# A change to a kernel

A Trainium2 kernel in raw Bass. Each change is traced through the code before it is run; then its result is given, and at the end why.

## The inputs

From the reference program:

~~~python
D_MODEL = 2048
BATCH = 1
SEQ = 256
DEPTH = 1
HEAD_DIM = 128
GRID_W = 64
Q_BLOCK = 128
EPS = 1e-6
A_HEADS = D_MODEL // (2 * HEAD_DIM)
A_KV_HEADS = A_HEADS // 4
A_GROUP = A_HEADS // A_KV_HEADS
A_ROPE_THETA = 10000.0
AXIAL_DIM = HEAD_DIM // 2
B_VDIM = 2 * HEAD_DIM
B_HEADS = D_MODEL // (2 * B_VDIM)
PARTIAL_ROPE_DIM = HEAD_DIM // 4
PARTIAL_ROPE_THETA = 500000.0
A_Q = A_HEADS * HEAD_DIM
A_KV = A_KV_HEADS * HEAD_DIM
B_QK = B_HEADS * 2 * HEAD_DIM
B_V = B_HEADS * B_VDIM
D_IN = A_Q + 2 * A_KV + 2 * B_QK + B_V
D_MIX = A_Q + B_V
D_FF = 5632
DEPTH_2 = 2
CTX_LEN = 256
POOL_WIDTH = D_MODEL // 4
CONV_WIDTH = D_MODEL // 4
NA_WIDTH = D_MODEL - POOL_WIDTH - CONV_WIDTH
MIX_WIDTH = POOL_WIDTH + NA_WIDTH + CONV_WIDTH
POOL_WINDOWS = (2, 4, 8, 16)
POOL_GROUP = POOL_WIDTH // len(POOL_WINDOWS)
NA_HEAD_DIM = 64
NA_HEADS = NA_WIDTH // NA_HEAD_DIM
NA_KH = 8
NA_KW = 16
ROPE_THETA = 10000.0
CONV_K = 31
NORM_EPS = 1e-6
LN_EPS = 1e-5
OFF_A_V = 0
def setup_inputs(seed=0):
    out = dict(first_inputs(seed))
    for name, value in second_inputs(seed + 1).items():
        if name != "x":
            out[name + "_2"] = value
    return out
def setup_inputs(seed=0):
    import zlib
    import numpy as np
    out = dict(_drawn_inputs(seed))
    spreads = {}
    factors = {'ffn1_norm': 5.081,
     'mix_norm': 3.025,
     'a_q_norm': 8.0,
     'a_k_norm': 8.0,
     'b_q_norm': 4.934,
     'b_k_norm': 4.578,
     'b_subln': 5.887,
     'ffn2_norm': 8.0,
     'out_norm': 2.875,
     'ctx_2': 2.794,
     'b_mod_2': 8.0,
     'norm_g_2': 8.0,
     'pool_scale_2': 4.243,
     'na_rpb_2': 24.703,
     'conv_dw_b_2': 57.762,
     'conv_ln_g_2': 42.021,
     'conv_ln_b_2': 64.0,
     'conv_pw_b_2': 60.247,
     'final_norm_g_2': 21.201}
    for name, (base, spread) in spreads.items():
        noise = np.random.default_rng([zlib.crc32(name.encode()), seed]).standard_normal(out[name].shape)
        drawn = base * np.exp(spread * noise) if base else spread * noise
        out[name] = __import__('jax').numpy.asarray(drawn.astype(out[name].dtype))
    for name, factor in factors.items():
        out[name] = (out[name] * factor).astype(out[name].dtype)
    return out
~~~

## The kernel

This version passes the check below. Parts that the changes do not touch are left out, as marked.

~~~python
from contextlib import ExitStack
import numpy as np
import concourse.bass as bass
from concourse import mybir
F32 = mybir.dt.float32
F32R = mybir.dt.float32r
ACT = mybir.ActivationFunctionType
ALU = mybir.AluOpType
AX = mybir.AxisListType.X
P = 128
D = 2048
KT = D // P
L = 256
# ... lines 14 to 18 left out
HD = 128
A_HEADS, B_HEADS = 8, 4
SCALE = HD ** -0.5
LAMBDA_INIT = 0.2
NA_H, NA_D = 16, 64
GRID = 64
RPB_R, RPB_C = 15, 31
# ... lines 26 to 30 left out
LOOK = 2
RING = 4
KH = D // 2
MODS = 96
def rope_tables():
    t = np.arange(L, dtype=np.float32)
    rows, cols = np.floor(t / GRID).astype(np.float32), (t % GRID).astype(np.float32)
# ... lines 38 to 48 left out
def pool_matrices():
    m = np.zeros((len(POOLS), L, L), np.float32)
    for g, w in enumerate(POOLS):
        for t in range(L):
            lo, hi = max(t - w // 2, 0), min(t + (w - w // 2) - 1, L - 1)
# ... lines 54 to 56 left out
def bias_rows(rpb):
    q, k = np.arange(GRID)[:, None], np.arange(GRID)[None, :]
    first = np.clip(q - 8, 0, GRID - 16)
    cols = np.clip(k - q + RPB_C // 2, 0, RPB_C - 1)
    rows = np.arange(6)[None, :] + 5 - np.arange(2)[:, None]
    b = rpb[:, :, rows[:, None, :, None], cols[None, :, None, :]]
# ... lines 63 to 66 left out
        self.pieces, self.taken, self.groups, self.fulls, self.turns = pieces, taken, groups, fulls, turns
def build(nc, a, out, xs_dram):
    ctx = ExitStack()
    with ctx:
        sem_names = """raw0 raw1 raw2 raw3 hi_made lo_made pieces_used acc_done acc_taken tp_done tg_full tg_hi
# ... lines 72 to 81 stand in the diff
        def at(name, offset, shape, dt=F32):
            top[0] = max(top[0], base + offset + 4 * int(np.prod(shape[1:])))
            return nc.alloc_sbuf_tensor_at(name, shape, dt, offset=base + offset)
        K1 = 1024
        raw = at("raw", 0, [P, RING, 2 * CH])
        hi = at("hi", 16 * K1, [P, RING, CH], F32R)
        lo = at("lo", 24 * K1, [P, RING, CH], F32R)
        H = 32 * K1
        Q = 96 * K1
# ... lines 91 to 118 left out
        hT = [at("hT_hi", H, [P, KT, 2 * L], F32R), at("hT_lo", H + 32 * K1, [P, KT, 2 * L], F32R)]
        x4 = at("x4", Q, [P, 4, D])
        tm2 = at("tm2", Q + 32 * K1, [P, 2, CH])
        tm3 = at("tm3", Q + 40 * K1, [P, CH])
        sdg = at("sdg", Q + 100 * K1, [P, 4, P])
# ... lines 124 to 129 stand in the diff
        psc = at("psc", Q + 50 * K1, [P, CH])
        pdT = at("pdT", Q + 52 * K1, [P, 4, 2 * L])
        gatb = at("gatb", Q + 48 * K1, [P, 2, D])
# ... lines 133 to 141 left out
        pr = at("pr", H + 8 * K1, [P, 4, CH])
# ... lines 143 to 157 left out
        ident = keep("ident", [P, P])
# ... lines 159 to 178 left out
        mx = keep("mx", [P, 2, 2])
        nm4 = keep("nm4", [P, 4, 2])
        sm4 = keep("sm4", [P, 4, 2])
        rr4 = keep("rr4", [P, 4, 2])
# ... lines 183 to 191 left out
        acc = [ctx.enter_context(nc.psum_tensor(f"acc{i}", [P, CH], F32)) for i in range(4)]
# ... lines 193 to 195 left out
        phases = {}
        total = [0, 0, 0, 0, 0]
        def phase(name, pieces, taken, groups, fulls=0, turns=None):
            phases[name] = Phase(*total)
            for k, n in enumerate((pieces, taken, groups, fulls, groups if turns is None else turns)):
# ... lines 201 to 210 left out
        phase("at1", 0, 0, B_HEADS)
        phase("o1", 4 * 16, 8, 0)
        phase("n3", 0, 0, 8)
# ... lines 214 to 220 stand in the diff
            phase(f"n4{ly}", 0, 0, 32 if ly else 16, 32 if ly else 16, 0)
            phase(f"ca{ly}", 5 * 16, 5 * NT[ly], 0)
            for nm_, _, n, nt in SEGS[ly]:
                phase(f"s{ly}{nm_}", n * 16, n * nt, 0)
            phase(f"mx{ly}", 0, 0, 16, 0, 8)
# ... lines 226 to 232 left out
        TG = ((1, 0, 0, 0), (1, 1, 2, 1), (0, 0, 8, 0), (2, 0, 4, 1), (2, 1, 6, 0), (3, 0, 18, 1), (3, 1, 20, 0),
# ... lines 234 to 249 left out
        def o_done_at(eng, ph, n, t):
            if t == 0:
                eng.wait_ge(S["acc_done"], ph.done + n + 1)
            else:
                eng.wait_ge(S["pieces_used"], ph.pieces + O_END[n])
# ... lines 255 to 261 left out
        def wait(eng, name, value):
            if not isinstance(value, int) or value > 0:
                eng.wait_ge(S[name], value)
# ... lines 265 to 267 left out
        def kt_of(n):
            u, half = spot(n)
            return 2 * u + half
        def gate_at(nt, c, j):
            at_ = ((0, 8), (0, 9), (1, 3), (1, 4), (1, 7), (1, 8), (2, 3), (2, 4)) if nt == 4 else \
                ((0, 8), (1, 3), (2, 3), (3, 3))
            return [at_.index((c, j))] if (c, j) in at_ else []
        def strip_of(nt, i):
            return (i % 2, i // 2) if nt == 4 else (0, i)
        def o_bank(nt, k):
# ... lines 278 to 287 stand in the diff
        def x_kt(p):
            return p if p < 4 else p // 2 + 2 if p % 2 == 0 and p <= 26 else None
        def pool_places(ly):
# ... lines 291 to 302 left out
        def hi_piece(act, g):
            u, half = spot(g)
            if half == 0:
                act.wait_ge(S[f"raw{u % RING}"], 16 * (u // RING + 1))
            wait(act, "pieces_used", g + 1 - RING)
            act.activation(hi[:, g % RING, :], raw_piece(g), ACT.Copy).then_inc(S["hi_made"], 1)
        def lo_piece(dve, g):
            dve.wait_ge(S["hi_made"], g + 1)
            dve.tensor_tensor(lo[:, g % RING, :], raw_piece(g), hi[:, g % RING, :].bitcast(F32),
                              ALU.subtract).then_inc(S["lo_made"], 1)
# ... lines 313 to 319 left out
        def chunk_pieces(pe, src, nt, p0, kts, bank, free, after=None, before=None, apart=False, between=None):
            def high_product(j, t):
                if j == 0:
                    free(t)
                kt = kt_of(j)
                mm_high(pe, bank[t][:], src(0, kt, t), src(1, kt, t), (p0 + j) % RING, j == 0)
            def low_product(j, t):
                last = mm_low(pe, bank[t][:], src(0, kt_of(j), t), (p0 + j) % RING, j == kts - 1)
                if j == kts - 1 and t < nt - 1:
                    last.then_inc(S["acc_done"], 1)
                if t == nt - 1:
                    last.then_inc(S["pieces_used"], 1)
# ... lines 332 to 364 left out
        def bank_done(eng, ph, nt, c, t, kts=16):
            if t < nt - 1:
                eng.wait_ge(S["acc_done"], ph.done + (nt - 1) * c + t + 1)
            else:
                eng.wait_ge(S["pieces_used"], ph.pieces + kts * (c + 1))
# ... lines 370 to 410 left out
        def mod_load(eng, n):
            wait(eng, "mod_done", n - 1)
            ly, m = divmod(n, MODS)
            cols = slice(m // 2 * P, (m // 2 + 1) * P)
            eng.dma_start(mw[:, n % 2], a["wmt"][ly, cols, m % 2 * KH:(m % 2 + 1) * KH])\
               .then_inc(S[mod_landed(n)[0]], 16)
        block = ctx.enter_context(nc.Block())
        @block.sync
        def _(sp):
# ... lines 420 to 459 left out
            for ly in range(2):
# ... lines 461 to 483 left out
                last = phases[f"mx{ly}"]
# ... lines 485 to 498 left out
        def _(act):
# ... lines 500 to 643 left out
            def at1_side(s):
# ... lines 645 to 659 left out
                for g in now(T_AT, s - 5):
                    act.wait_ge(S["tq_done"], g + 1)
                    c0 = TG[g][2]
# ... lines 663 to 780 left out
            for ly in range(2):
                nt = NT[ly]
                z_side = (ca0_side, ca1_side)[ly]
                def ca_side(c, j, ly=ly, nt=nt, z_side=z_side):
                    z_side(c, j)
                    ph = phases[f"ca{ly}"]
                    if c in (2, 4) and 5 <= j < 5 + nt:
                        act.wait_ge(S["acc_taken"], ph.taken + c * nt)
                        t = j - 5
                        if c == 2:
                            act.activation(ca[:, 1, t], ca[:, 1, t], ACT.Sigmoid).then_inc(S["sig_made"], 1)
                        else:
                            act.activation(ca[:, 4, t], ca[:, 4, t], ACT.Silu).then_inc(S["ag_made"], 1)
                    if c == 3 and j in (2, 3, 8, 9):
                        k = (2, 3, 8, 9).index(j)
                        if k == 0:
                            act.wait_ge(S["pad_made"], 2 * (ly + 1))
                        act.wait_ge(S["yt_done"], 4 * ly + k + 1)
                        act.activation(yT[:, k, 0:nt // 2, PAD:PAD + L],
                                       tp[k % 2][:, 0:nt * P].rearrange("p (s n) -> p s n", n=L),
                                       ACT.Copy).then_inc(S["yt_taken"], 1)
                    if (c, j) in pool_places(ly)[1]:
                        g = pool_places(ly)[1].index((c, j))
                        act.wait_ge(S["pl_done"], 4 * ly + g + 1)
                        act.activation(pdT[:, g, 0:nt * P], cg[g % 2][:, 0:nt * P], ACT.Copy).then_inc(S["pl_taken"], 1)
                for n in range(LOOK):
                    z_side(0, n)
                stream(phases[f"ca{ly}"].pieces, 5, after=ca_side)
                def gate_c(c, j, ly=ly, nt=nt):
# ... lines 810 to 821 stand in the diff
                    k = (4 if ly else 0) + t
                    act.wait_ge(S["cz_done"], k + 1)
                    if t >= 2:
                        act.wait_ge(S["pw_done"], k - 1)
                    for c in range(4):
                        ins = act.activation(sT[:, t % 2, c * P:(c + 1) * P], cg[t % 2][:, c * P:(c + 1) * P], ACT.Silu,
# ... lines 828 to 830 left out
                def take_k(p):
                    act.wait_ge(S["cg_done"], cgs + 2 * p + 2)
                    act.activation(Tk[p % 2][:], cg[1][:], ACT.Copy).then_inc(S["cg_taken"], 1)
                def na_exp(u):
                    s = u % 4
                    act.wait_ge(S["m_ready"], 16 + u0 + u + 1)
                    if kinds[u % U][1] < 2:
                        act.activation(pr[:, s], pr[:, s], ACT.Exp, bias=nm4[:, s, 0:1], scale=-1.0,
                                       accum_out=sm4[:, s, 0:1]).then_inc(S["p_made"], 1)
                    else:
                        for t in range(2):
                            cols = slice(t * L, (t + 1) * L)
                            ins = act.activation(pr[:, s, cols], pr[:, s, cols], ACT.Exp, bias=nm4[:, s, t:t + 1], scale=-1.0,
                                                 accum_out=sm4[:, s, t:t + 1])
                        ins.then_inc(S["p_made"], 1)
                def na_pt(u):
                    act.wait_ge(S["pt_done"], u0 + u + 1)
                    act.wait_ge(S["o_done"], 12 + v0 + max(u // 2 - 1, 0))
                    act.activation(pt[:, u % 4], tp[u % 2][:], ACT.Copy).then_inc(S["pt_taken"], 1)
# ... lines 850 to 859 left out
                G = U // 2
# ... lines 861 to 865 left out
                if G == 2:
                    take_k(1)
                na_groups(step, nt)
                units += 8 * U
                cgs += 16
                def o_hi(n, ly=ly, nt=nt):
                    ph, dst = phases[f"mx{ly}"], hT[0][:, kt_of(n), 0:nt * P]
                    if n in O_TURNED:
                        k = O_TURNED.index(n)
                        act.wait_ge(S["tp_done"], ph.turns + k + 1)
# ... lines 876 to 882 stand in the diff
                    for i in gate_at(nt, c, j - 6):
                        who, k = strip_of(nt, i)
                        act.wait_ge(S["gs_done"], 8 * ly + i + 1)
                        act.activation(gatb[:, who, k * CH:(k + 1) * CH], cg[i % 2][:], ACT.Copy).then_inc(S["gs_taken"], 1)
# ... lines 887 to 911 left out
            act.wait_ge(S["rs_made"], norms[0])
            act.wait_ge(S["w_made"], x_w[0] + 8)
            act.activation(x4[:, 0], x4[:, 0], ACT.Copy, scale=zs[:, 0:1]).then_inc(S["y_made"], 1)
            act.wait_ge(S["y_made"], 1)
# ... lines 916 to 918 left out
        def _(dve):
# ... lines 920 to 924 left out
                dve.tensor_tensor(dst, src, dst_hi, ALU.subtract).then_inc(S["tg_lo"], 1)
# ... lines 926 to 965 left out
            def z_full(ph, src, n, streams):
                f0 = ph.fulls + later(streams)
                wait(dve, "tg_lo", ph.groups - ph.fulls + f0 + n - 1)
                cols = slice(streams[0] * L, (streams[-1] + 1) * L)
                dve.tensor_tensor(tm2[:, n % 2, cols], src[:, kt_of(n), cols], cg[int(streams == (1,))][:, cols], ALU.mult)\
                   .then_inc(S["tg_full"], 1)
            def z_lo(ph, n, streams):
                kt = kt_of(n)
                dve.wait_ge(S["tg_hi"], ph.groups + later(streams) + n + 1)
                for who in streams:
                    cols = slice(who * L, (who + 1) * L)
# ... lines 977 to 980 left out
            def mod_part(n):
# ... lines 982 to 986 left out
                dst = modp[:, m % 2, ly * (MODS // 2) + m // 2]
# ... lines 988 to 991 left out
            def gate_up(ph, gates, ly, extra):
                def u_lo(c, f):
                    cols = slice(4 * c + 2 * f, 4 * c + 2 * f + 2)
# ... lines 995 to 1092 left out
            def proj_take(pos, t):
                if t == 0 and 3 <= pos <= 6:
                    dve.wait_ge(S["tq_done"], (2, 5, 7, 9)[pos - 3])
                dst = kav[:, t] if pos == 0 else qkc[:, (pos - 1) % 2, t] if pos < 7 else vd[:, t, (pos - 7) * CH:(pos - 6) * CH]
# ... lines 1097 to 1100 left out
            def axial_tables(k):
                g = gbc[:, k].rearrange("p (b s n) -> p b s n", b=2, s=2)
                dve.tensor_tensor(tA[:, k, 0], ropa[:, 0], both_tiles(gbc[:, k], HD), ALU.mult)
                for t in range(2):
                    dst, sn = (v.rearrange("p (b s n) -> p b s n", b=2, s=2) for v in (tA[:, k, 1, t], ropa[:, 1, t]))
# ... lines 1106 to 1143 left out
            def k_scaled(pos, t):
                nh, c0 = (2, 0) if pos == 0 else (4, 4 * pos - 2)
# ... lines 1146 to 1180 left out
                dve.tensor_copy(ob[:, h], tp[1][:].rearrange("p (t n) -> p t n", n=L)).then_inc(S["o_taken"], 1)
# ... lines 1182 to 1271 left out
                dve.tensor_tensor(xv, acc[2 * (c % 2) + t][:], xv, ALU.add).then_inc(S["acc_taken"], 1)
# ... lines 1273 to 1294 left out
                dve.tensor_tensor(v, v, gain, ALU.mult).then_inc(S["w_made"], 1)
# ... lines 1296 to 1317 left out
                dve.tensor_tensor(cst[:, t], x1[:, t, 3 * CH:D], ogc[:], ALU.mult).then_inc(S["w_made"], 1)
# ... lines 1319 to 1356 left out
                    dve.tensor_tensor(tm3[:], acc[3][:], gatb[:, 1, 3 * CH:D], ALU.mult).then_inc(S["tmp_made"], 1)
                    dve.wait_ge(S["tmp_made"], 16)
                    xv = x4[:, 3, 3 * CH:D]
                    dve.tensor_tensor(xv, tm3[:], xv, ALU.add).then_inc(S["acc_taken"], 1)
# ... lines 1361 to 1375 left out
            for ly in range(2):
# ... lines 1377 to 1380 left out
                    dve.tensor_copy(ca[:, CA[i][1], t], acc[first_bank(nt, i) + t][:]).then_inc(S["acc_taken"], 1)
                z_side = (ca0_side, ca1_side)[ly]
                def ca_side(c, j, ly=ly, nt=nt, z_side=z_side):
# ... lines 1384 to 1387 left out
                        dve.tensor_tensor(ca[:, 0, t], ca[:, 0, t], ca[:, 1, t], ALU.mult).then_inc(S["glu_made"], 1)
# ... lines 1389 to 1392 left out
                    if c == 4 and j in ((9, 10, 14, 15) if ly == 0 else (14, 15)):
# ... lines 1394 to 1397 left out
                        dve.wait_ge(S["ag_made"], 4 * ly + t + 1)
                        link(dve.tensor_tensor(ya[:, t], cg[t % 2][:], psc[:], ALU.mult))
                        dve.tensor_tensor(ya[:, t], ya[:, t], ca[:, 4, t], ALU.mult).then_inc(S["py_taken"], 1)
# ... lines 1401 to 1403 left out
                dve.wait_ge(S["yt_taken"], 4 * ly + 4)
                ns_ = nt // 2
                def rope(c, j, ly=ly):
                    p, r = divmod(16 * c + j - LOOK, 4)
                    xv = qkvg[:, 0:2, 0:2, p * P:(p + 1) * P]
                    if r == 0:
                        dve.wait_ge(S["na_in"], 32 * (ly + 1))
                        wait(dve, "st_dve", 8 * ly + p)
# ... lines 1412 to 1421 left out
                    else:
                        dve.wait_ge(S["rot_made"], 3 * (8 * ly + p + 1))
                        dve.tensor_tensor(xv, rot[:, 0], rot[:, 1], ALU.add).then_inc(S["st_dve"], 1)
                for nm_, c0, n_, snt in SEGS[ly]:
                    def tap(i, s, c0=c0):
                        j = i + c0
                        dve.wait_ge(S["conv_step"], j * 16 + (132 * ly + s + 1))
                        c, kk = s % 4, s // 4
                        yv = yT[:, c, 0:ns_, bass.ds(j * 4 + kk, L)]
# ... lines 1431 to 1436 stand in the diff
                    stream(phases[f"s{ly}{nm_}"], n_, snt, take4, extra=tap, after=rope if nm_ == "v" else None)
                for t in range(nt):
                    dve.wait_ge(S["cf_done"], (4 if ly else 0) + t + 1)
                    link(dve.bn_stats(bn[:, t], acc[t][:]))
# ... lines 1441 to 1444 left out
                dve.wait_ge(S["cf_sd"], ly + 1)
                link(dve.reciprocal(sv[:, 0:nt], sv[:, 0:nt]))
                U = 6 if nt == 4 else 4
                u0, v0, kinds = units, units // 2, kinds_of(nt)
                dve.wait_ge(S["acc_taken"], phases[f"mx{ly}"].taken)
                cg0 = 12 + 16 * ly
                G = U // 2
# ... lines 1452 to 1455 left out
                def na_max(u):
                    s = u % 4
                    e, t = kinds[u % U]
                    dve.wait_ge(S["s_done"], 16 + u0 + u + 1)
# ... lines 1460 to 1462 left out
                    if t < 2:
                        first = (2 * (u // U) + e) * 6 * GRID + (2 - 2 * t) * GRID
                        w = ball[:, first:first + L]
                        both = bass.AP(tensor=w.tensor, offset=w.offset, ap=[w.ap[0], [NA_H * 6 * GRID - first, 2], [1, L]])
                        dve.tensor_tensor_reduce(pr[:, s].rearrange("p (s n) -> p s n", n=L),
                                                 acc[e][:].rearrange("p (s n) -> p s n", n=L), both, -1.0, 3e38, ALU.add,
                                                 ALU.min, nm4[:, s, 0:1]).then_inc(S["m_ready"], 1)
                    else:
                        for k in range(2):
                            cols = slice(k * L, (k + 1) * L)
# ... lines 1473 to 1501 stand in the diff
                        if g + 1 < 8 * G:
                            na_max(u)
                    na_out(g - 1)
                dve.wait_ge(S["gc_made"], 4 * ly + nt)
                def conv_gate(t):
# ... lines 1507 to 1512 left out
                    for k in range(2):
                        cols = slice(k * L, (k + 1) * L)
                        ins = dve.tensor_tensor(r2[k], tp[t % 2][:, cols], cpb[:, cols], ALU.add)
                    link(ins)
                    for k in range(2):
                        cols = slice(k * L, (k + 1) * L)
                        ins = dve.tensor_tensor(gC[:, t, cols], r2[k], gC[:, t, cols], ALU.mult)
                    ins.then_inc(S["yc_made"], 1)
                for t in range(nt):
                    if t >= 2:
                        dve.wait_ge(S["cz_done"], (4 if ly else 0) + t - 1)
                    dve.tensor_scalar(zb[:, t % 2], acc[t][:], mv[:, t, 0:1], sv[:, t:t + 1], ALU.subtract,
                                      ALU.mult).then_inc(S["z_made"], 1)
                    if t >= 2:
                        conv_gate(t - 2)
                conv_gate(nt - 2)
# ... lines 1529 to 1537 stand in the diff
                units += 8 * U
# ... lines 1539 to 1550 stand in the diff
                    cols = bass.ds(i * CH, CH)
                    if t == 0:
                        if i == 0:
                            dve.wait_ge(S["x4r_in"], 32 if ly == 0 else 48)
                        dve.wait_ge(S["gs_taken"], 8 * ly + nt // 2 * (i + 1))
                    dve.wait_ge(S["acc_taken"], phases[f"o2{ly}"].taken + t - 1 + nt * i)
                    dve.tensor_tensor(tm2[:, t % 2], acc[first_bank(nt, i) + t][:], gatb[:, t // 2, cols], ALU.mult)\
                       .then_inc(S["tmp_made"], 1)
                    v = (16 if ly else 0) + t + 1 + nt * i
                    dve.wait_ge(S["tmp_made"], v)
                    xv = x4[:, t, cols]
                    dve.tensor_tensor(xv, tm2[:, t % 2], xv, ALU.add).then_inc(S["acc_taken"], 1)
                def o2_side(c, j, ly=ly, nt=nt):
                    if c == 0 and j < 16:
                        o_low(j)
                    for i in gate_at(nt, c, j):
                        who, k = strip_of(nt, i)
                        wait(dve, "gs_done", 8 * ly + i - 1)
                        if i == 0:
                            dve.wait_ge(S["tp_done"], phases[f"mx{ly}"].turns + 4)
                        dve.tensor_tensor(dg[:, i % 2].rearrange("p (k n) -> p k n", n=P),
                                          ident[:].unsqueeze(1).broadcast_to([P, 4, P]),
                                          mG[:, ly, who, 4 * k:4 * k + 4].unsqueeze(2).broadcast_to([P, 4, P]),
                                          ALU.mult).then_inc(S["gate_diag"], 1)
# ... lines 1575 to 1608 left out
            dve.tensor_scalar(x4[:, 1], x4[:, 1], zs[:, 1:2], None, ALU.mult).then_inc(S["y1_made"], 1)
        @block.tensor
        def _(pe):
# ... lines 1612 to 1615 left out
            def z_turn(src, t0, d0):
                for f in range(2):
                    z_turned[0] += 1
                    wait(pe, "zt_taken", z_turned[0] - 2)
                    for k in range(2):
                        for t in range(2):
                            cols = slice(d0 + (2 * f + k) * P, d0 + (2 * f + k + 1) * P)
# ... lines 1623 to 1643 left out
            def gate_up(ph, nph, gates, turn):
# ... lines 1645 to 1654 left out
                for c in range(FC):
                    p0 = ph.pieces + 32 * c
                    for j in range(32):
# ... lines 1658 to 1661 left out
                        for t in range(2):
# ... lines 1663 to 1670 left out
                            if kt == KT - 1:
                                pe.wait_ge(S["lo_made"], p0 + j + 1)
                                last = mm_low(pe, acc[2 * half + t][:], h1[0][:, kt, t * P:(t + 1) * P],
# ... lines 1674 to 1676 left out
                        if kt < KT - 1:
                            pe.wait_ge(S["lo_made"], p0 + j + 1)
                            for t in range(2):
                                last = mm_low(pe, acc[2 * half + t][:], h1[0][:, kt, t * P:(t + 1) * P],
                                              (p0 + j) % RING, False)
                        last.then_inc(S["pieces_used"], 1)
# ... lines 1683 to 1687 left out
            def down_proj(ph, gates, u_turn, after, apart=False):
                def last_rows(j):
                    pe.wait_ge(S["tg_lo"], ph.groups - (2 if kt_of(j) < FT - 4 else 0))
# ... lines 1691 to 1694 left out
                for c in range(4):
# ... lines 1696 to 1700 left out
                    chunk_pieces(pe, lambda h, kt, t: uT[h][:, kt, t * P:(t + 1) * P], 2, ph.pieces + DK * c, DK,
                                 acc[2 * (c % 2):2 * (c % 2) + 2], free, lambda j, c=c: beside(c, j),
                                 last_rows if c == 0 else None, apart and c == 3)
            def pair_stream(ph, src, chunks, odd):
                for c in range(chunks):
                    b = first_bank(2, c + odd)
                    chunk_pieces(pe, src, 2, ph.pieces + 16 * c, 16, acc[b:b + 2],
                                 lambda t, c=c: pe.wait_ge(S["acc_taken"], ph.taken + 2 * (c - 2) + t + 1))
            def stream(ph, src, chunks, nt, before):
                for c in range(chunks):
# ... lines 1711 to 1716 stand in the diff
                        wait(pe, "acc_taken", ph.taken + 2 * (c - 2) + t + 1)
                    def used(h, kt, t, c=c):
                        if c == 0 and ready and (h, t) == (0, 0):
                            ready(kt)
                        return src(h, kt, t)
                    chunk_pieces(pe, used, 2, ph.pieces + 16 * c, 16, acc[2 * (c % 2):2 * (c % 2) + 2], free,
# ... lines 1723 to 1725 left out
            def hT_tile(h, kt, t):
                return hT[h][:, kt, t * P:(t + 1) * P]
            pe.wait_ge(S["cols_taken"], 2)
            fill(acc[3], 4)
            pe.wait_ge(S["const_in"], 16 * 2)
            pe.transpose(acc[0][:, 0:NV], vrow[:], ident[0:NV, 0:NV]).then_inc(S["cols_made"], 1)
# ... lines 1732 to 1736 left out
            def rows_turn():
                pe.wait_ge(S["tg_lo"], phases["n1"].groups + 7)
# ... lines 1739 to 1756 left out
            def heads_turn(g):
                pos, half, _, bank = TG[g]
# ... lines 1759 to 1765 left out
                for e in range(2):
                    for t in range(2):
                        c0 = (2 * half + e) * HD
# ... lines 1769 to 1791 left out
            def head_values(q):
                pe.wait_ge(S["cg_taken"], q + 1)
                wait(pe, "oh_lo", q)
                c0 = (2 + q // 4) * HD
# ... lines 1796 to 1842 left out
            for c, kt0, n in O_PARTS:
# ... lines 1844 to 1847 left out
                for k in range(n):
# ... lines 1849 to 1857 left out
                    for t in range(2):
                        last = mm_low(pe, acc[2 * (c % 2) + t][:], oT_hi[:, kt, t * P:(t + 1) * P], (ph.pieces + i) % RING,
# ... lines 1860 to 1893 left out
            def z_stream(ph, nph, nt, after):
                for p in range(32 if nt == 2 else 0):
# ... lines 1896 to 1906 left out
                    for t in range(2):
                        last = mm_low(pe, acc[2 * c + t][:], hT_tile(0, kt, t), (ph.pieces + p) % RING, j == KT - 1)
# ... lines 1909 to 1920 left out
            for ly in range(2):
                nt = NT[ly]
                def ca_side(c, j, ly=ly, nt=nt):
                    if ly:
                        ca1_side(c, j)
                    if (c, j) == (2, 13) or (c, j) == (3, 3):
                        c0 = 0 if c == 2 else 2
                        pe.wait_ge(S["glu_made"], 4 * ly + nt)
                        wait(pe, "zt_taken", z_turned[0])
                        if c0:
                            pe.wait_ge(S["yt_taken"], 4 * ly + 2)
                        for k in range(c0, c0 + 2):
                            for t in range(nt):
                                ins = pe.transpose(tp[k % 2][:, t * P:(t + 1) * P], ca[:, 0, t, k * P:(k + 1) * P], ident[:])
                            ins.then_inc(S["yt_done"], 1)
                    if (c, j) in pool_places(ly)[0]:
                        g = pool_places(ly)[0].index((c, j))
                        if g == 0:
                            pe.wait_ge(S["ca_const_in"], 48 * (ly + 1))
                            pe.wait_ge(S["acc_taken"], phases[f"ca{ly}"].taken + 3 * nt)
                            pe.wait_ge(S["tg_lo"], phases[f"ca{ly}"].groups)
                        if g >= 2:
                            pe.wait_ge(S["pl_taken"], 4 * ly + g - 1)
# ... lines 1944 to 1947 left out
                        ins.then_inc(S["pl_done"], 1)
                    if c == 4 and j in ((4, 5, 10, 11) if ly == 0 else (9, 10)):
                        t = ((4, 5, 10, 11) if ly == 0 else (9, 10)).index(j)
                        if t == 0:
                            pe.wait_ge(S["pl_taken"], 4 * ly + 4)
                        if t >= 2:
                            pe.wait_ge(S["py_taken"], 4 * ly + t - 1)
                        for g in range(4):
                            ins = pe.matmul(cg[t % 2][:, g * P:(g + 1) * P], pdT[:, g, t * P:(t + 1) * P], wpool[:, g, :],
                                            start=True, stop=True)
                        ins.then_inc(S["py_done"], 1)
                z_stream(phases[f"ca{ly}"], phases[f"n4{ly}"], nt, ca_side)
# ... lines 1960 to 1966 stand in the diff
                    before = snt
                pe.wait_ge(S["py_taken"], 4 * ly + nt)
                fill(cg[0], 4)
                pe.wait_ge(S["conv_step"], 132 * (ly + 1))
                pe.wait_ge(S["yt_taken"], 4 * (ly + 1))
                for t in range(nt):
                    pe.wait_ge(S["acc_taken"], phases[f"mx{ly}"].taken - 4 + t + 1)
                    for c in range(4):
                        ins = pe.transpose(acc[t][:, c * P:(c + 1) * P], cv[:, c, t * P:(t + 1) * P], ident[:])
# ... lines 1976 to 1992 left out
                U = 6 if nt == 4 else 4
                u0, v0, kinds = units, units // 2, kinds_of(nt)
                G = U // 2
                def staged(p):
                    pe.wait_ge(S["st_dve"], 8 * ly + p + 1)
# ... lines 1998 to 2002 left out
                def na_scores(g):
                    pair, t = g // G, kinds[2 * g % U][1]
                    if g % G == 0:
                        pe.wait_ge(S["cg_taken"], cgs + 2 * pair + 2)
                    pe.wait_ge(S["m_ready"], 16 + u0 + 2 * g)
                    q, kk = Tq[pair % 2], Tk[pair % 2]
                    for tt in range(1 if t < 2 else 2):
                        for e in range(2):
                            r = slice(e * NA_D, (e + 1) * NA_D)
                            if t < 2:
                                ins = pe.matmul(acc[e][:], q[r, t * P:(t + 1) * P], kk[r, :], start=True, stop=True)
                            else:
                                ins = pe.matmul(acc[e][:, tt * L:(tt + 1) * L], q[r, L + tt * P:L + (tt + 1) * P],
                                                kk[r, L:2 * L], start=True, stop=True)
# ... lines 2017 to 2044 stand in the diff
                def step(g):
                    p = g // G
                    if g % G == (G - 2) and p < 7:
                        staged(p + 1)
                    if g + 1 < 8 * G:
                        na_scores(g + 1)
# ... lines 2051 to 2057 stand in the diff
                for t in range(nt):
                    if t + 1 < nt:
                        normed_turn(t + 1)
# ... lines 2061 to 2076 left out
                pe.wait_ge(S["pt_taken"], units)
                ring = 8 // nt
                def o_turn(n, ly=ly, nt=nt, ring=ring):
                    ph, kt, k = phases[f"mx{ly}"], kt_of(n), O_TURNED.index(n)
                    if k >= ring:
                        pe.wait_ge(S["tg_lo"], ph.groups + O_TURNED[k - ring] + 1)
                    if k in (2, 3):
                        pe.wait_ge(S["o_taken"], o_total(ly + 1))
                    for t in range(nt):
                        src = ya[:, t, kt * P:(kt + 1) * P] if kt < 4 else gC[:, t, (kt - 12) * P:(kt - 11) * P]
# ... lines 2087 to 2123 left out
        def _(pool):
# ... lines 2125 to 2180 left out
def kernel(**inputs):
# ... lines 2182 to 2189 left out
    arrays.update(cosa=cosa, sina=sina, cosb=cosb, sinb=sinb, cosn=cosn, sinn=sinn, pmat=pool_matrices(),
                  ident=np.eye(P, dtype=np.float32))
# ... lines 2192 to 2198 left out
~~~

## The check

Each version is built for the chip and then run in the instruction-level simulator with its race detector on. The run must end, and the outputs must be finite and agree with the reference within bounds. A version can fail by a data race, a semaphore race, a deadlock, NaN or inf, wrong values, a read of memory that it has not written, or a refusal by the build. The simulator fills memory that was never written with NaN and refuses most reads of bytes that still belong to an earlier tile.

## Change 1, to the kernel above

~~~diff
--- before.py
+++ after.py
@@ -72,10 +72,10 @@
             tg_lo ss_made var_made sd_made const_in rows_in cols_made cols_taken gate_act dve_step
              x_in0 x_in1 x_in2 x_in3 sq_made oh_hi oh_lo rope_in roped qk_ss qk_sd cg_done cg_taken s_done m_ready p_made pn_made
             o_done o_taken lam_e ob_made x4_in xs_out ctx_in c_raw c_again modg0 modg1 modd0 modd1 mod_done silu_c
-            ca_const_in glu_made gates_made yt_done yt_taken pl_done pl_taken py_done py_taken pad_made
+            ca_const_in glu_made yt_done yt_taken pl_done pl_taken py_done py_taken pad_made
             conv_step cf_in cf_done z_made cz_done s_made pw_done yc_made na_in bias_in nil_made rot_made
-            st_dve pt_done pt_taken gs_done gs_taken x4r_in fin_in y_out gate_diag rs_made cf_sd zt_done zt_taken w_made og_in s_diag sbc_done mods_made y1_made sig_made ag_made gc_made hq_made tq_done tq_taken
-            tmp_made y_made gr_made gt_done gt_taken""".split()
+            st_dve pt_done pt_taken gs_done gs_taken x4r_in fin_in y_out gate_diag rs_made pr_made cf_sd zt_done zt_taken w_made og_in s_diag sbc_done mods_made y1_made sig_made ag_made gc_made hq_made tq_done tq_taken
+            tmp_made y_made""".split()
         S = {n: ctx.enter_context(nc.semaphore(n)) for n in sem_names}
         base = (nc.sbuf_base + 63) // 64 * 64
         top = [base]
@@ -124,6 +124,7 @@
         zst2 = at("zst2", Q + 64 * K1, [P, KT, 2 * L])
         sqj2 = at("sqj2", Q + 36 * K1, [P, 2, CH])
         qkvg = at("qkvg", Q, [P, 4, 4, 2 * CH])
+        gT = at("gT", Q + 48 * K1, [P, 8, 2 * L])
         ca = at("ca", Q, [P, 5, 4, CH])
         pmat = at("pmat", Q + 40 * K1, [P, 2, 4, L])
         wpool = at("wpool", Q + 48 * K1, [P, 4, P])
@@ -214,7 +215,7 @@
         phase("g2", FC * 32, FC * 2, 2 * FC)
         phase("d2", 4 * DK, 8, 0)
         SEGS = [[(nm_, 2 * k, 2, 4) for k, nm_ in enumerate("qkvg")],
-                [("q", 0, 2, 2), ("k", 2, 2, 4), ("v", 4, 2, 4), ("g", 6, 2, 2)]]
+                [("q", 0, 2, 2), ("k", 2, 2, 4), ("v", 4, 2, 4), ("g", 6, 2, 4)]]
         NT = [4, 2]
         CA = ((10, 0), (11, 1), (0, 3), (1, 4), (12, 2))
         for ly in range(2):
@@ -278,10 +279,9 @@
             return tp[k % 2][:] if nt == 4 else (tp[0], tp[1], acc[2], acc[3])[k % 4][:, 0:L]
         O_TURNED = (0, 1, 2, 3, 12, 13, 14, 15)
         def head_rows(nt, n):
-            k = kt_of(n) - 4
-            return qkvg[:, 3, 0:nt, k * P:(k + 1) * P]
-        def tok_tiles(v):
-            return v.rearrange("p (t n) -> p t n", n=P)
+            return gT[:, kt_of(n) - 4, 0:nt * P]
+        def g_bank(nt, b):
+            return acc[b][:, 0:nt * P]
         def shared(p):
             m, r = divmod(p, 4)
             return m % 2, 4 * (m // 2) + r
@@ -810,12 +810,17 @@
                     if c == 0 and 5 <= j < 5 + nt:
                         act.wait_ge(S["acc_taken"], phases[f"ca{ly}"].taken + 5 * nt)
                         act.activation(gC[:, j - 5], ca[:, 2, j - 5], ACT.Silu).then_inc(S["gc_made"], 1)
-                for k, (nm_, _, n_, _) in enumerate(SEGS[ly]):
+                for k, (nm_, _, n_, _) in enumerate(SEGS[ly][0:3]):
                     stream(phases[f"s{ly}{nm_}"].pieces, n_, after=gate_c if k == 0 else None)
+                ph = phases[f"s{ly}g"]
+                for c in range(2):
+                    for j in range(LOOK, 16 + LOOK):
+                        hi_piece(act, ph.pieces + 16 * c + j)
+                    for b in range(4):
+                        bank_done(act, ph, 4, c, b)
+                        act.activation(gT[:, 4 * c + b, 0:nt * P], g_bank(nt, b), ACT.Silu).then_inc(S["acc_taken"], 1)
                 U = 6 if nt == 4 else 4
                 u0, v0, kinds = units, units // 2, kinds_of(nt)
-                act.wait_ge(S["acc_taken"], phases[f"mx{ly}"].taken)
-                act.activation(qkvg[:, 3, 0:nt], qkvg[:, 3, 0:nt], ACT.Silu).then_inc(S["gates_made"], 1)
                 act.wait_ge(S["z_made"], (5 if ly else 0) + 1)
                 act.activation(sv[:, 0:nt], sv[:, 0:nt], ACT.Sqrt).then_inc(S["cf_sd"], 1)
                 for t in range(nt):
@@ -876,7 +881,7 @@
                         act.activation(dst, o_bank(nt, k), ACT.Copy).then_inc(S["tg_hi"], 1)
                     else:
                         act.wait_ge(S["o_taken"], o_total(ly + 1))
-                        act.activation(tok_tiles(dst), head_rows(nt, n), ACT.Copy).then_inc(S["tg_hi"], 1)
+                        act.activation(dst, head_rows(nt, n), ACT.Copy).then_inc(S["tg_hi"], 1)
                 def o2_side(c, j, ly=ly, nt=nt):
                     if c == 0 and j < 16:
                         o_hi(j)
@@ -1431,6 +1436,12 @@
                         av = cv[:, c, 0:nt * P].rearrange("p (s n) -> p s n", n=L)
                         dve.scalar_tensor_tensor(out=av, in0=yv, scalar=dw[:, ly, bass.ds(j * 16 + s, 1)], in1=av,
                                                  op0=ALU.mult, op1=ALU.add).then_inc(S["conv_step"], 1)
+                    if nm_ == "g":
+                        for i in range(n_):
+                            for j in range(LOOK, 16 + LOOK):
+                                lo_piece(dve, phases[f"s{ly}g"].pieces + 16 * i + j)
+                                tap(i, j - LOOK)
+                        break
                     def take4(i, t, c0=c0, nm_=nm_, snt=snt):
                         bank = acc[first_bank(snt, i + (nm_ == "q")) + t]
                         dve.tensor_copy(qkvg[:, c0 // 2, t, bass.ds(i * CH, CH)], bank[:]).then_inc(S["acc_taken"], 1)
@@ -1473,29 +1484,29 @@
                             ins = dve.tensor_tensor_reduce(pr[:, s, cols], acc[e][:, cols], nil, -1.0, 3e38, ALU.add, ALU.min,
                                                            nm4[:, s, k:k + 1])
                         ins.then_inc(S["m_ready"], 1)
-                def na_gate(g):
+                def na_norm(g):
                     s, t = 2 * g % 4, kinds[2 * g % U][1]
                     n = 2 if t == 2 else 1
                     dve.wait_ge(S["p_made"], 16 + u0 + 2 * g + 2)
-                    wait(dve, "gr_made", v0 + g - 1)
+                    wait(dve, "pr_made", u0 + 2 * g - 2)
                     link(dve.reciprocal(rr4[:, s:s + 2, 0:n], sm4[:, s:s + 2, 0:n]))
-                    for k in range(n):
-                        gv = qkvg[:, 3, t + k, g // G * P:(g // G + 1) * P].rearrange("p (e d) -> p e d", d=NA_D)
-                        ins = dve.tensor_tensor(gv, gv, rr4[:, s:s + 2, k:k + 1].broadcast_to([P, 2, NA_D]), ALU.mult)
-                    ins.then_inc(S["gr_made"], 1)
+                    for e in range(2):
+                        for k in range(n):
+                            cols = slice(k * L, 2 * L if n == 1 else (k + 1) * L)
+                            ins = dve.tensor_scalar(pr[:, s + e, cols], pr[:, s + e, cols], rr4[:, s + e, k:k + 1], None,
+                                                    ALU.mult)
+                        ins.then_inc(S["pr_made"], 1)
                 def na_out(g):
                     t = kinds[2 * g % U][1]
                     n = 2 if t == 2 else 1
-                    cols = slice(g % 2 * L, g % 2 * L + n * P)
-                    block = qkvg[:, 3, t:t + n, g // G * P:(g // G + 1) * P]
-                    dve.wait_ge(S["gt_done"], v0 + g + 1)
-                    dve.tensor_copy(block, tok_tiles(acc[3][:, cols])).then_inc(S["gt_taken"], 1)
+                    block = gT[:, g // G, t * P:(t + n) * P]
                     dve.wait_ge(S["o_done"], 12 + v0 + g + 1)
-                    dve.wait_ge(S["gt_taken"], v0 + g + 1)
-                    dve.tensor_tensor(block, tok_tiles(acc[2][:, cols]), block, ALU.mult).then_inc(S["o_taken"], 1)
+                    dve.tensor_tensor(block, acc[2 + g % 2][:, 0:n * P], block, ALU.mult)\
+                       .then_inc(S["o_taken"], 1)
                 def step(g):
                     p = g // G
-                    na_gate(g - 1)
+                    if g < 8 * G:
+                        na_norm(g)
                     if g % G == (G - 2) and p < 7:
                         take_q(p + 1)
                     for u in (2 * g + 2, 2 * g + 3):
@@ -1529,9 +1540,9 @@
                 take_q(0)
                 conv_gate(nt - 1)
                 dve.wait_ge(S["yc_made"], (4 if ly else 0) + nt)
-                dve.wait_ge(S["gates_made"], ly + 1)
                 for u in range(4):
                     na_max(u)
+                na_norm(0)
                 if G == 2:
                     take_q(1)
                 na_groups(step, nt)
@@ -1539,12 +1550,8 @@
                 def o_low(n, ly=ly, nt=nt):
                     dve.wait_ge(S["tg_hi"], phases[f"mx{ly}"].groups + n + 1)
                     high, low = (h[:, kt_of(n), 0:nt * P] for h in hT)
-                    if n in O_TURNED:
-                        dve.tensor_tensor(low, o_bank(nt, O_TURNED.index(n)), high.bitcast(F32),
-                                          ALU.subtract).then_inc(S["tg_lo"], 1)
-                    else:
-                        dve.tensor_tensor(tok_tiles(low), head_rows(nt, n), tok_tiles(high.bitcast(F32)),
-                                          ALU.subtract).then_inc(S["tg_lo"], 1)
+                    src = o_bank(nt, O_TURNED.index(n)) if n in O_TURNED else head_rows(nt, n)
+                    dve.tensor_tensor(low, src, high.bitcast(F32), ALU.subtract).then_inc(S["tg_lo"], 1)
                 for n in range(LOOK):
                     o_low(n)
                 def add_gated(i, t, ly=ly, nt=nt):
@@ -1711,6 +1718,35 @@
                     chunk_pieces(pe, src, nt, ph.pieces + 16 * c, 16, acc,
                                  lambda t, c=c: wait(pe, "acc_taken", ph.taken + nt * (c - 1) + t + 1 if c else
                                                      ph.taken + min(t + 1 - before, 0)))
+            def turned_stream(ph, chunks, nt):
+                for c in range(chunks):
+                    p0 = ph.pieces + 16 * c
+                    def high_product(j, b):
+                        if j == 0:
+                            pe.wait_ge(S["acc_taken"], ph.taken + 4 * (c - 1) + b + 1)
+                        w = hi[:, (p0 + j) % RING, b * P:(b + 1) * P]
+                        for h in range(2):
+                            pe.matmul(g_bank(nt, b), w, hT[h][:, kt_of(j), 0:nt * P], start=(j == 0 and h == 0), stop=False)
+                    def low_product(j, b):
+                        last = pe.matmul(g_bank(nt, b), lo[:, (p0 + j) % RING, b * P:(b + 1) * P],
+                                         hT[0][:, kt_of(j), 0:nt * P], start=False, stop=j == 15)
+                        if j == 15 and b < 3:
+                            last.then_inc(S["acc_done"], 1)
+                        if b == 3:
+                            last.then_inc(S["pieces_used"], 1)
+                    for j in range(16):
+                        if 0 < j < 15:
+                            pe.wait_ge(S["hi_made"], p0 + j + 1)
+                            for b in range(4):
+                                high_product(j, b)
+                            pe.wait_ge(S["lo_made"], p0 + j + 1)
+                            for b in range(4):
+                                low_product(j, b)
+                        else:
+                            pe.wait_ge(S["lo_made"], p0 + j + 1)
+                            for b in range(4):
+                                high_product(j, b)
+                                low_product(j, b)
             def stream2(ph, src, chunks, after, ready=None):
                 for c in range(chunks):
                     def free(t, c=c):
@@ -1960,7 +1996,9 @@
                 pe.wait_ge(S["tg_lo"], phases[f"ca{ly}"].groups)
                 before = nt
                 for nm_, _, n_, snt in SEGS[ly]:
-                    if snt == 2:
+                    if nm_ == "g":
+                        turned_stream(phases[f"s{ly}g"], n_, nt)
+                    elif snt == 2:
                         pair_stream(phases[f"s{ly}{nm_}"], hT_tile, n_, int(nm_ == "q"))
                     else:
                         stream(phases[f"s{ly}{nm_}"], hT_tile, n_, snt, before=before)
@@ -2017,28 +2055,21 @@
                             if t < 2 or tt:
                                 ins.then_inc(S["s_done"], 1)
                 def na_turn(u):
-                    pe.wait_ge(S["p_made"], 16 + u0 + u + 1)
+                    pe.wait_ge(S["pr_made"], u0 + u + 1)
                     pe.wait_ge(S["pt_taken"], max(u0 + u - 1, 0))
                     for j in range(4):
                         src = pr[:, u % 4, j * P:(j + 1) * P] if kinds[u % U][1] < 2 else \
                             pr[:, u % 4, (j % 2) * L + j // 2 * P:(j % 2) * L + j // 2 * P + P]
                         ins = pe.transpose(tp[u % 2][:, j * P:(j + 1) * P], src, ident[:])
                     ins.then_inc(S["pt_done"], 1)
-                def na_gate(g):
-                    t, c0 = kinds[2 * g % U][1], g % 2 * L
-                    pe.wait_ge(S["gr_made"], v0 + g + 1)
-                    pe.wait_ge(S["o_taken"], B_HEADS + v0 + max(g - 1, 0))
-                    for k in range(2 if t == 2 else 1):
-                        ins = pe.transpose(acc[3][:, c0 + k * P:c0 + (k + 1) * P],
-                                           qkvg[:, 3, t + k, g // G * P:(g // G + 1) * P], ident[:])
-                    ins.then_inc(S["gt_done"], 1)
                 def na_values(g):
-                    t, c0 = kinds[2 * g % U][1], g % 2 * L
+                    t = kinds[2 * g % U][1]
                     w, first, n = (P, 0, 4) if t < 2 else (L, 2, 2)
                     pe.wait_ge(S["pt_taken"], u0 + 2 * g + 2)
+                    pe.wait_ge(S["o_taken"], B_HEADS + v0 + max(g - 1, 0))
                     for j in range(n):
                         for e in range(2):
-                            ins = pe.matmul(acc[2][e * NA_D:(e + 1) * NA_D, c0:c0 + w],
+                            ins = pe.matmul(acc[2 + g % 2][e * NA_D:(e + 1) * NA_D, 0:w],
                                             qkvg[:, 2, first + j, pair_cols(0, g // G, e * NA_D, NA_D)],
                                             pt[:, (2 * g + e) % 4, j * w:(j + 1) * w], start=(j == 0), stop=(j == n - 1))
                     ins.then_inc(S["o_done"], 1)
@@ -2051,7 +2082,6 @@
                     for u in (2 * g, 2 * g + 1):
                         if g < 8 * G:
                             na_turn(u)
-                    na_gate(g - 1)
                     na_values(g - 1)
                 fill(cg[0], 6)
                 normed_turn(0)
~~~

### Trace

1. Hunks in order.
- Semaphores: drops `gates_made`, `gr_made`, `gt_done`, `gt_taken`; adds `pr_made`.
- New `gT` at `Q + 48 * K1`, [P, 8, 512] fp32.
- `SEGS[1]` "g": tile count 2 becomes 4.
- `head_rows` returns `gT`; new `g_bank`; `tok_tiles` removed.
- ScalarE: streams q, k, v only; the g loop does `hi_piece`, then Silu from `acc[b]` into `gT`, incrementing `acc_taken`; old Silu and its `acc_taken` wait removed.
- `o_hi` reads `gT`.
- VectorE: g segment does `lo_piece` and `tap` only.
- `na_gate` becomes `na_norm` (scales `pr` in place); `na_out` multiplies `gT` by `acc[2 + g % 2]`.
- `gates_made` wait removed, `na_norm(0)` added.
- `o_low` reads `gT`.
- TensorE: `turned_stream` into `acc[0..3]`, and its call.
- `na_turn` waits on `pr_made`; `na_gate` removed; `na_values` takes its `o_taken` wait and alternates banks.

2. Space of `gT`: 8 × 512 × 4 = 16 KiB, Q+48K to Q+64K. That is the slot `qkvg[:, 3]` (each slot 4 × 1024 × 4 = 16 KiB), which no longer gets written. `top` does not grow. Also there: `ca[:, 4]`? `ca` slots are 8 KiB, so `ca` ends at Q+40K. `wpool`, `psc`, `pdT` (Q+48K to Q+60K) and `gatb` overlap.

3. Is the first `gT` write ordered after the readers of `wpool`, `psc`, `pdT`? It follows `bank_done(act, ph, 4, 0, 0)`, so TensorE finished g matmuls issued after the `py_done` matmuls; the Trainium skill (PSUM — Partial Sum Buffer) states that matmuls start and complete in program order. `psc` is read by a linked VectorE op. TensorE waits in `high_product` for `acc_taken >= ph.taken - 4 + b + 1`, made by later `take4` copies on VectorE; the link body is left out. The later `gatb` write waits `gs_done`, whose producer is left out; it replaced reads of the same bytes by `o_hi` and `o_low` before the change too.

4. Counts of the g phase. `phase(..., n * 16, n * nt)` gives taken 8 for both layers; ScalarE increments 2 × 4 = 8. `acc_done` gets 3 per chunk, matching `bank_done` with nt = 4: c = 0, b = 0..2 wait done+1..3; c = 1 wait done+4..6; b = 3 waits pieces+16, +32. The formula for `done` is left out. `pieces_used` rises once per j, 16 per chunk.

5. Can `acc_taken` be met by the wrong producer? c = 0 waits taken−3..taken, the four last v takes (VectorE; v has 4 tiles in both layers). ScalarE's first increment needs `acc_done` done+1, after j = 15, after TensorE passed all four waits, so it cannot fill them. c = 1 waits taken+1..4, ScalarE only, one bank each. After the segment `mx.taken - 4 + t + 1` names the Silu of bank t, chunk 1, in both layers. VectorE's `wait_ge(S["acc_taken"], phases[f"mx{ly}"].taken)` now covers all `gT` writes before `na_out`, so dropping `gates_made` loses nothing.

6. Deadlock in the ScalarE loop? Chunk 0 makes pieces 2..17. Piece 17 waits `pieces_used >= p+17+1-4 = p+14`, met after j = 13. TensorE j = 15 needs `lo_made` p+16, from piece 15, already issued. Then the four Silus free chunk 1. Chunk 1 makes 18..33, two pieces into the next phase, as the prologue `for n in range(LOOK): z_side(0, n)` and `divmod(16 * c + j - LOOK, 4)` imply for `stream`. VectorE mirrors this: `lo_piece` 33 needs `hi_made` p+34, issued before the Silus.

7. `tap` numbering: waits `conv_step >= j * 16 + 132 * ly + s + 1` with s = j − LOOK = 0..15. For c0 = 6, i = 1, s = 15 the wait is 112 + 16 = 128 + 132·ly. The total 132 = 4 initial + 128 taps; tap number m (from 0) waits m + 1, the tap four steps back with 4 initial increments, which is the last write of the same `cv[:, c]`. s from 0 to 15 fits `dw[..., j * 16 + s]`. Final count 132 meets TensorE's wait.

8. Operands of `turned_stream`. Stationary `hi[:, slot, b*P:(b+1)*P]` is float32r [128,128]; moving `hT[h][:, kt, 0:nt*P]` is float32r, 512 or 256 columns, within one bank. Output is features × tokens, which is the `gT` layout: chunk c, block b gives feature block 4c + b. `start` is set once per bank, on j = 0, h = 0. Products hi·hT_hi, hi·hT_lo, lo·hT_hi are the three terms. The ring slot is released on b = 3's low product, the last reader. ScalarE reads bank b while TensorE writes b+1: distinct banks.

9. `pr_made` counts: two per g, 16G = 8U per layer, matching `u0`. `na_turn(u)` waits u0+u+1, the increment for e = u % 2. `na_norm(0)` runs before the steps; TensorE's `na_values(g - 1)` and the guard `g < 8 * G` show steps g = 1..8G, so `na_norm` covers 0..8G−1 once each, provided `na_groups` (left out) starts at 1.

10. `rr4` reuse: `na_norm(g)` rewrites slots last read by `na_norm(g-2)`, whose increments end at u0 + 2(g−2) + 2 = u0+2g−2, the wait printed. Each `then_inc` sits on the last k only; earlier ops are covered by queue order plus the later completion, the pattern of `ins.then_inc(S["m_ready"], 1)`. The reciprocal is linked before its use as scalar. In-place read of `pr` follows `p_made` 16+u0+2g+2. For t < 2, cols = 0:512 with one scalar; for t = 2, two halves with scalar k, matching `na_exp`.

11. `pr` reuse by `na_max(u)`: in step g it writes slots (2g+2)%4, last written by `na_norm(g-1)` and read by `na_turn(2g-2)`. The waits of `na_max` at lines 1460 to 1462 are left out. It waits `s_done` for u = 2g+2, scores issued in TensorE step g, after the turns of step g−1, which waited `pr_made` u0+2g; completion of that matmul closes both. ScalarE's rewrite of `sm4` waits `m_ready`, issued after the linked reciprocal.

12. Cycle in the steady state? Step 1: VectorE `na_norm(1)` needs exps 2, 3, whose maxes precede it. `na_max(4)` needs scores(2), which waits `m_ready` +4, met. `na_out(0)` needs values(0): `pt_taken` +2 and `o_taken` base. TensorE turns 2, 3 first, needing `pr_made` +4, already made. No cycle. Prologue: `na_max(2)` needs scores(1) before `na_norm(0)`; the TensorE prologue order is left out. If turns 0, 1 precede scores(1) there, a deadlock follows; `step` puts scores(g+1) before turns of g, the safe order.

13. Banks 2, 3: values(g) waits `o_taken` 4+v0+g−1, meaning `na_out(g-2)`, the same bank. `na_out(g)` reads bank 2+g%2 while values(g+1) writes the other. The two e groups use quadrants 0–1 and 2–3, independent per the same page. First use: `acc[2]`, `acc[3]` readers `zb`; values(0) depends on `pr_made`, later on VectorE than `na_max` after the `yc_made` wait. `na_out` blocks are written once each; layer 1 has t ∈ {0, 1}, columns 0:256, all written by Silu. `o_low` waits `tg_hi`, which follows `o_total`.

14. No certain fault was found. The riskiest new access is the in-place scaling of `pr` between Exp and transpose, closed by the `p_made` wait and `pe.wait_ge(S["pr_made"], u0 + u + 1)`. Remaining doubt lies in the left-out prologue, the overlap of `gT` with `psc` and `gatb`, and float32r stationary slices. The forecast is a pass.

Verdict before the run: it passes the check (chance of passing: 77 in 100).

### Result

The version passed the check. It also gave the right result on a Trainium2 chip.

## Why change 1 passed

A near version failed with a data race:

~~~text
PsumBankConflict: PSUM bank conflict (core 0): DVE READ(acc2) and the earlier PE WRITE(acc2) both use PSUM bank 2, partitions 0-31, and nothing orders them: the earlier instruction is PE instruction #11206 and engine DVE is only synchronized with PE instructions through #11203.
Prior Instruction I-30721 :  PE Matmult out=[dt.float32@acc2_set+256:[[512, 64], [1, 256]]] in=[dt.float32@pt_113_set+1280:[[2048, 128], [1, 256]], dt.float32@qkvg_93_set+12160:[[16384, 128], [1, 64]]] start_tensor_calc=False stop_tensor_calc=True tile_size=(128, 64) tile_position=(0, 0) 
[cut]
~~~

From that version to this one (the hunks that bear on the fault; 3 others are left out):

~~~diff
--- before.py
+++ after.py
@@ -1503,5 +1502,5 @@
                     block = gT[:, g // G, t * P:(t + n) * P]
                     dve.wait_ge(S["o_done"], 12 + v0 + g + 1)
-                    dve.tensor_tensor(block, acc[2][:, g % 2 * L:g % 2 * L + n * P], block, ALU.mult)\
+                    dve.tensor_tensor(block, acc[2 + g % 2][:, 0:n * P], block, ALU.mult)\
                        .then_inc(S["o_taken"], 1)
                 def step(g):
@@ -2065,5 +2064,5 @@
                     ins.then_inc(S["pt_done"], 1)
                 def na_values(g):
-                    t, c0 = kinds[2 * g % U][1], g % 2 * L
+                    t = kinds[2 * g % U][1]
                     w, first, n = (P, 0, 4) if t < 2 else (L, 2, 2)
                     pe.wait_ge(S["pt_taken"], u0 + 2 * g + 2)
@@ -2071,5 +2070,5 @@
                     for j in range(n):
                         for e in range(2):
-                            ins = pe.matmul(acc[2][e * NA_D:(e + 1) * NA_D, c0:c0 + w],
+                            ins = pe.matmul(acc[2 + g % 2][e * NA_D:(e + 1) * NA_D, 0:w],
                                             qkvg[:, 2, first + j, pair_cols(0, g // G, e * NA_D, NA_D)],
                                             pt[:, (2 * g + e) % 4, j * w:(j + 1) * w], start=(j == 0), stop=(j == n - 1))
~~~

The most fragile place is the PSUM buffer between `na_values` and `na_out`. TensorE's `pe.wait_ge(S["o_taken"], B_HEADS + v0 + max(g - 1, 0))` covers only `na_out(g-2)`, so by that wait alone values(g+1) may run while `na_out(g)` reads. This is safe because both sides use `acc[2 + g % 2]`: neighbouring groups sit in different banks, and the wait orders reuse of a bank two groups later.

The near version kept both groups in `acc[2]`, at column offset `g % 2 * L`. The message shows a PE write at `acc2_set+256` from `pt` and `qkvg`, an odd group's `na_values`, unordered with a DVE read of bank 2, likely `na_out` of the previous even group. The rule is in the message and in the Trainium skill (PSUM — Partial Sum Buffer): two engines on one bank and quadrant collide even at disjoint columns.

The kernel before the change also split `acc[2]` by columns. There `na_out(g)` waited on `gt_done` and `o_done`, and TensorE issued `na_gate` and `na_values` together; ahead of values(g+1), TensorE's `na_gate(g+1)` waited for the `gr_made` increment that VectorE's `na_gate(g+1)` makes in step g+2, after `na_out(g)` in step g+1. The change removed that wait: in the last step the guard `if g < 8 * G` skips both `na_norm` and the turns, so there no `pr_made` wait orders the last values after the `na_out` of the group before. Freeing `acc[3]` gave the second bank.

The trace in hindsight. Step 13 decided it: the `o_taken` wait names `na_out(g-2)`, the same bank, while values(g+1) writes the other. Step 14 ranked the `pr` scaling as the riskiest access; the near version shows the `acc[2 + g % 2]` alternation was.

Step 7 holds on recount: tap m waits for m + 1 increments, and with 4 initial ones the count m + 1 is reached when tap m − 4 has finished. The four initial increments are in left-out lines; they are inferred from the total of 132 less 128 taps.

Steps 3, 4, 9, 11 and 12 rested on left-out lines. The result settles the prologue order, the `gT` overlap and the float32r stationary slices.

To carry over. When a matmul result is double-buffered in PSUM and the only wait reaches two groups back, check that the two buffers are different banks; two column halves of one bank on the same partitions collide when nothing else orders the two engines' accesses.
